# Pool-engine wait handling before the indirect DMAs of the MoE gather and scatter loop

A Trainium2 kernel in raw Bass, reviewed for correctness before it was run.

## The reference

~~~python
import jax
import jax.numpy as jnp
from jax import lax
import numpy as np
D_MODEL = 1024
BATCH = 1
SEQ = 512
DEPTH = 1
CHUNK = 64
N_META = 16
PAD_FRONT = (-N_META) % CHUNK
CONV_DIM = D_MODEL
CONV_WIDTH = 31
M_HEADS = 4
M_DV = D_MODEL // M_HEADS
M_DK = M_DV // 2
M_DIM = M_HEADS * M_DV
QK_SCALE = M_DK ** -0.5
N_EXPERTS = 32
TOP_K = 4
D_FF = D_MODEL
SWIGLU_ALPHA = 1.702
SWIGLU_LIMIT = 7.0
MOE_BLOCK = 128
NORM_EPS = 1e-5
NEG_GATE = -1.0e4
GLU_OFF = 0
Q_OFF = GLU_OFF + 2 * CONV_DIM
K_OFF = Q_OFF + M_HEADS * M_DK
V_OFF = K_OFF + M_HEADS * M_DK
I_OFF = V_OFF + M_DIM
F_OFF = I_OFF + M_HEADS
O_OFF = F_OFF + M_HEADS
GC_OFF = O_OFF + M_DIM
GM_OFF = GC_OFF + D_MODEL
N_IN = GM_OFF + D_MODEL
kernel_name = 'hybrid_conformer_mlstm_moe_block'
def rms_norm(x, g):
    xf = x.astype(jnp.float32)
    y = xf * lax.rsqrt(jnp.mean(xf * xf, axis=-1, keepdims=True) + NORM_EPS)
    return (y * g.astype(jnp.float32)).astype(x.dtype)
def layer_norm(x, g, b):
    xf = x.astype(jnp.float32)
    mu = jnp.mean(xf, axis=-1, keepdims=True)
    var = jnp.mean(jnp.square(xf - mu), axis=-1, keepdims=True)
    y = (xf - mu) * lax.rsqrt(var + NORM_EPS)
    return (y * g.astype(jnp.float32) + b.astype(jnp.float32)).astype(x.dtype)
def conformer_conv(zc, dw_w, dw_b, ln_g, ln_b, pw_w, pw_b):
    a, gate = jnp.split(zc, 2, axis=-1)
    y = a * jax.nn.sigmoid(gate)
    y = lax.conv_general_dilated(
        y, dw_w[:, None, :].astype(y.dtype), window_strides=(1,),
        padding=[(CONV_WIDTH - 1, 0)], dimension_numbers=('NWC', 'WIO', 'NWC'),
        feature_group_count=CONV_DIM) + dw_b
    y = jax.nn.silu(layer_norm(y, ln_g, ln_b))
    return y @ pw_w + pw_b
def mlstm_chunkwise(q, k, v, ig, lf):
    bsz, nh, length, dk = q.shape
    dv = v.shape[-1]
    nc = length // CHUNK
    q = q.reshape(bsz, nh, nc, CHUNK, dk)
    k = k.reshape(bsz, nh, nc, CHUNK, dk)
    v = v.reshape(bsz, nh, nc, CHUNK, dv)
    ig = ig.reshape(bsz, nh, nc, CHUNK)
    b = jnp.cumsum(lf.reshape(bsz, nh, nc, CHUNK), axis=-1)
    g = b[..., -1]
    a = g[..., None] - b + ig
    m_loc = jnp.max(a, axis=-1)
    w = jnp.exp(a - m_loc[..., None])
    c_loc = jnp.einsum('bhcs,bhcsv,bhcsk->bhcvk', w, v, k)
    n_loc = jnp.einsum('bhcs,bhcsk->bhck', w, k)
    def step(carry, inp):
        c_st, n_st, m_st = carry
        c_l, n_l, m_l, g_c = inp
        m_new = jnp.maximum(g_c + m_st, m_l)
        s_old = jnp.exp(g_c + m_st - m_new)
        s_loc = jnp.exp(m_l - m_new)
        c_new = s_old[..., None, None] * c_st + s_loc[..., None, None] * c_l
        n_new = s_old[..., None] * n_st + s_loc[..., None] * n_l
        return (c_new, n_new, m_new), (c_st, n_st, m_st)
    init = (jnp.zeros((bsz, nh, dv, dk), jnp.float32),
            jnp.zeros((bsz, nh, dk), jnp.float32),
            jnp.zeros((bsz, nh), jnp.float32))
    xs = (jnp.moveaxis(c_loc, 2, 0), jnp.moveaxis(n_loc, 2, 0),
          jnp.moveaxis(m_loc, 2, 0), jnp.moveaxis(g, 2, 0))
    _, (c_prev, n_prev, m_prev) = lax.scan(step, init, xs)
    c_prev = jnp.moveaxis(c_prev, 0, 2)
    n_prev = jnp.moveaxis(n_prev, 0, 2)
    m_prev = jnp.moveaxis(m_prev, 0, 2)
    causal = jnp.tril(jnp.ones((CHUNK, CHUNK), dtype=bool))
    d_log = jnp.where(causal, b[..., :, None] - b[..., None, :] + ig[..., None, :], -jnp.inf)
    inter_log = b + m_prev[..., None]
    m_t = jnp.maximum(inter_log, jnp.max(d_log, axis=-1))
    s = jnp.einsum('bhctk,bhcsk->bhcts', q, k) * jnp.exp(d_log - m_t[..., None])
    inter_sc = jnp.exp(inter_log - m_t)
    num = (jnp.einsum('bhcts,bhcsv->bhctv', s, v)
           + inter_sc[..., None] * jnp.einsum('bhctk,bhcvk->bhctv', q, c_prev))
    den = jnp.sum(s, axis=-1) + inter_sc * jnp.einsum('bhctk,bhck->bhct', q, n_prev)
    h = num / jnp.maximum(jnp.abs(den), jnp.exp(-m_t))[..., None]
    return h.reshape(bsz, nh, length, dv)
def mlstm_branch(z, norm_g, out_w):
    bsz, length, _ = z.shape
    def to_heads(cols, dh):
        return cols.reshape(bsz, length, M_HEADS, dh).transpose(0, 2, 1, 3).astype(jnp.float32)
    q = to_heads(z[..., Q_OFF:K_OFF], M_DK) * QK_SCALE
    k = to_heads(z[..., K_OFF:V_OFF], M_DK)
    v = to_heads(z[..., V_OFF:I_OFF], M_DV)
    ig = z[..., I_OFF:F_OFF].astype(jnp.float32).transpose(0, 2, 1)
    lf = jax.nn.log_sigmoid(z[..., F_OFF:O_OFF].astype(jnp.float32)).transpose(0, 2, 1)
    pad4 = ((0, 0), (0, 0), (PAD_FRONT, 0), (0, 0))
    pad3 = pad4[:3]
    h = mlstm_chunkwise(jnp.pad(q, pad4), jnp.pad(k, pad4), jnp.pad(v, pad4),
                        jnp.pad(ig, pad3, constant_values=NEG_GATE), jnp.pad(lf, pad3))
    h = h[:, :, PAD_FRONT:].transpose(0, 2, 1, 3)
    h = h * lax.rsqrt(jnp.mean(h * h, axis=-1, keepdims=True) + NORM_EPS)
    h = h.reshape(bsz, length, M_DIM) * norm_g.astype(jnp.float32)
    o = jax.nn.sigmoid(z[..., O_OFF:GC_OFF])
    return (o * h.astype(z.dtype)) @ out_w
def moe_ffn(xt, router_w, router_b, w1, b1, w2, b2):
    n_tok, d = xt.shape
    logits = xt.astype(jnp.float32) @ router_w.astype(jnp.float32) + router_b.astype(jnp.float32)
    top_val, top_idx = lax.top_k(logits, TOP_K)
    gates = jax.nn.softmax(top_val, axis=-1).astype(xt.dtype)
    n_asg = n_tok * TOP_K
    flat_e = top_idx.reshape(-1)
    order = jnp.argsort(flat_e)
    sorted_e = flat_e[order]
    counts = jnp.bincount(flat_e, length=N_EXPERTS)
    padded = (counts + MOE_BLOCK - 1) // MOE_BLOCK * MOE_BLOCK
    grp_start = jnp.cumsum(counts) - counts
    pad_end = jnp.cumsum(padded)
    pad_start = pad_end - padded
    dest_sorted = (pad_start[sorted_e] + jnp.arange(n_asg) - grp_start[sorted_e]).astype(jnp.int32)
    n_blocks = -(-n_asg // MOE_BLOCK) + N_EXPERTS
    slot_tok = jnp.full((n_blocks * MOE_BLOCK,), n_tok, jnp.int32).at[dest_sorted].set(
        (order // TOP_K).astype(jnp.int32))
    blk_e = jnp.minimum(jnp.searchsorted(pad_end, jnp.arange(n_blocks) * MOE_BLOCK, side='right'),
                        N_EXPERTS - 1)
    x_ext = jnp.concatenate([xt, jnp.zeros((1, d), xt.dtype)], axis=0)
    xs = x_ext[slot_tok].reshape(n_blocks, MOE_BLOCK, d)
    def expert_block(args):
        xb, e = args
        hcat = xb @ w1[e] + b1[e]
        h_glu, h_lin = jnp.split(hcat, 2, axis=-1)
        h_glu = jnp.minimum(h_glu, SWIGLU_LIMIT)
        h_lin = jnp.clip(h_lin, -SWIGLU_LIMIT, SWIGLU_LIMIT)
        act = h_glu * jax.nn.sigmoid(SWIGLU_ALPHA * h_glu) * (h_lin + 1.0)
        return act @ w2[e] + b2[e]
    ys = lax.map(expert_block, (xs, blk_e)).reshape(n_blocks * MOE_BLOCK, d)
    dest = jnp.zeros((n_asg,), jnp.int32).at[order].set(dest_sorted).reshape(n_tok, TOP_K)
    return jnp.einsum('nk,nkd->nd', gates, ys[dest])
def setup_inputs(seed: int = 0) -> dict:
    key = jax.random.key(seed)
    ks = jax.random.split(key, 24)
    D = D_MODEL
    nrm = jax.random.normal
    b_in = 0.02 * nrm(ks[4], (DEPTH, N_IN), jnp.float32)
    b_in = b_in.at[:, F_OFF:O_OFF].add(jnp.linspace(3.0, 6.0, M_HEADS))
    return {
        'x': nrm(ks[0], (BATCH, SEQ, D), jnp.float32),
        'meta_tokens': nrm(ks[1], (N_META, D), jnp.float32),
        'norm_mix_g': 1.0 + 0.02 * nrm(ks[2], (DEPTH, D), jnp.float32),
        'w_in': nrm(ks[3], (DEPTH, D, N_IN), jnp.float32) * D ** -0.5,
        'b_in': b_in,
        'conv_dw_w': nrm(ks[5], (DEPTH, CONV_WIDTH, CONV_DIM), jnp.float32) * CONV_WIDTH ** -0.5,
        'conv_dw_b': 0.02 * nrm(ks[6], (DEPTH, CONV_DIM), jnp.float32),
        'conv_ln_g': 1.0 + 0.02 * nrm(ks[7], (DEPTH, CONV_DIM), jnp.float32),
        'conv_ln_b': 0.02 * nrm(ks[8], (DEPTH, CONV_DIM), jnp.float32),
        'conv_pw_w': nrm(ks[9], (DEPTH, CONV_DIM, D), jnp.float32) * CONV_DIM ** -0.5,
        'conv_pw_b': 0.02 * nrm(ks[10], (DEPTH, D), jnp.float32),
        'mlstm_norm_g': 1.0 + 0.02 * nrm(ks[11], (DEPTH, M_DIM), jnp.float32),
        'mlstm_out_w': nrm(ks[12], (DEPTH, M_DIM, D), jnp.float32) * M_DIM ** -0.5,
        'w_out': nrm(ks[13], (DEPTH, D, D), jnp.float32) * D ** -0.5,
        'norm_ffn_g': 1.0 + 0.02 * nrm(ks[14], (DEPTH, D), jnp.float32),
        'router_w': nrm(ks[15], (DEPTH, D, N_EXPERTS), jnp.float32) * D ** -0.5,
        'router_b': 0.01 * nrm(ks[16], (DEPTH, N_EXPERTS), jnp.float32),
        'expert_w1': nrm(ks[17], (DEPTH, N_EXPERTS, D, 2 * D_FF), jnp.float32) * D ** -0.5,
        'expert_b1': 0.02 * nrm(ks[18], (DEPTH, N_EXPERTS, 2 * D_FF), jnp.float32),
        'expert_w2': nrm(ks[19], (DEPTH, N_EXPERTS, D_FF, D), jnp.float32) * D_FF ** -0.5,
        'expert_b2': 0.02 * nrm(ks[20], (DEPTH, N_EXPERTS, D), jnp.float32),
        'final_norm_g': 1.0 + 0.02 * nrm(ks[21], (D,), jnp.float32),
    }
def reference(x, meta_tokens, norm_mix_g, w_in, b_in, conv_dw_w, conv_dw_b, conv_ln_g, conv_ln_b,
              conv_pw_w, conv_pw_b, mlstm_norm_g, mlstm_out_w, w_out, norm_ffn_g, router_w, router_b,
              expert_w1, expert_b1, expert_w2, expert_b2, final_norm_g):
    bsz, seq, d = x.shape
    meta = jnp.broadcast_to(meta_tokens.astype(x.dtype)[None], (bsz, N_META, d))
    h = jnp.concatenate([meta, x], axis=1)
    for l in range(DEPTH):
        u = rms_norm(h, norm_mix_g[l])
        z = u @ w_in[l] + b_in[l]
        conv_out = conformer_conv(z[..., GLU_OFF:Q_OFF], conv_dw_w[l], conv_dw_b[l], conv_ln_g[l],
                                  conv_ln_b[l], conv_pw_w[l], conv_pw_b[l])
        mlstm_out = mlstm_branch(z, mlstm_norm_g[l], mlstm_out_w[l])
        g_conv = jax.nn.sigmoid(z[..., GC_OFF:GM_OFF])
        g_mlstm = jax.nn.sigmoid(z[..., GM_OFF:N_IN])
        h = h + (g_conv * conv_out + g_mlstm * mlstm_out) @ w_out[l]
        u2 = rms_norm(h, norm_ffn_g[l])
        h = h + moe_ffn(u2.reshape(-1, d), router_w[l], router_b[l], expert_w1[l], expert_b1[l],
                        expert_w2[l], expert_b2[l]).reshape(h.shape)
    return rms_norm(h, final_norm_g)[:, N_META:]
_drawn_inputs = setup_inputs
def setup_inputs(seed=0):
    import zlib
    import numpy as np
    out = dict(_drawn_inputs(seed))
    spreads = {}
    factors = {'expert_b1': 5.495, 'expert_b2': 6.268, 'final_norm_g': 2.746}
    for name, (base, spread) in spreads.items():
        noise = np.random.default_rng([zlib.crc32(name.encode()), seed]).standard_normal(out[name].shape)
        drawn = base * np.exp(spread * noise) if base else spread * noise
        out[name] = jnp.asarray(drawn.astype(out[name].dtype))
    for name, factor in factors.items():
        out[name] = (out[name] * factor).astype(out[name].dtype)
    return out
~~~

## The kernel before

This version passed the check below.

Parts that the change does not touch are left out, as marked.

~~~python
import concourse.bass as bass
from concourse import mybir
from contextlib import ExitStack
import numpy as np
F32 = mybir.dt.float32
F32R = mybir.dt.float32r
BF16 = mybir.dt.bfloat16
I32 = mybir.dt.int32
U32 = mybir.dt.uint32
ACT = mybir.ActivationFunctionType
ALU = mybir.AluOpType
AX = mybir.AxisListType
P = 128
D = 1024
SEQ = 512
META = 16
NT = META + SEQ
HALF = NT // 2
KT = D // P
TT = SEQ // P
HEADS = 4
DV = D // HEADS
DK = DV // 2
VW = DV + 1
CHUNKS = TT + 1
CONV_W = 31
PADL = CONV_W - 1 - META
CIN = PADL + NT
QK_SCALE = DK ** -0.5
EPS = 1e-5
NE = 32
TOPK = 4
DFF = D
ALPHA = 1.702
LIMIT = 7.0
GRP = 256
GT = GRP // P
MASKED = 1.0e30
GATE_OFF = D
Q_OFF = 2 * D
K_OFF = Q_OFF + HEADS * DK
V_OFF = K_OFF + HEADS * DK
I_OFF = V_OFF + D
F_OFF = I_OFF + HEADS
O_OFF = F_OFF + HEADS
GC_OFF = O_OFF + D
GM_OFF = GC_OFF + D
F_ROW = 32
W_ROW, FLOOR_ROW = 32, 64
ROWS = 96
GLU_PAIR, QK_PAIR, V_PAIR, SIG_PAIR, PW_PAIR, OW_PAIR, WO_PAIR = 0, 4, 6, 8, 14, 16, 18
B_A, B_Q, B_SIG, LN_G, LN_B, PW_B, MN_G, DW_B = 0, 16, 24, 48, 56, 64, 72, 80
VEC_ROWS = 88
SLOTS = 96
TG = SLOTS // 32
CG = 4
PASSES = -(-SEQ // SLOTS)
NONE = 1 << 14
RING = 12
W1C = KT
RC = DFF * 2
def chunk_span(c):
    return (0, META) if c == 0 else (META + P * (c - 1), META + P * c)
def hybrid_block(nc, x, meta_tokens, norm_mix_g, w_in, b_in, conv_dw_w, conv_dw_b, conv_ln_g, conv_ln_b,
# ... lines 65 to 67 left out
    with ctx:
        def sem(name):
            return ctx.enter_context(nc.semaphore(name))
# ... lines 71 to 87 left out
        gates = at("gates", [P, 3 * KT, SEQ], F32, gates_at)
        top[0] += 2 * chan
        conv_in, _ = take("conv_in", [P, KT, CIN])
        u_lo, u_lo_at = take("u_lo", [P, KT, NT], F32R)
        conv, conv_at = take("conv", [P, KT, SEQ])
        q_sb, q_at = take("q_sb", [P, HEADS, SEQ])
        k_sb, _ = take("k_sb", [P, HEADS, NT])
        v_sb, v_at = take("v_sb", [P, TT, HEADS, VW])
        v_meta, _ = take("v_meta", [META, HEADS, VW])
        ring_end = top[0]
        probs, probs_at = take("probs", [P, HEADS, SEQ])
        state, state_at = take("state", [P, HEADS, VW])
        kw_sb, kw_at = take("kw_sb", [P, HEADS, DK])
        h_tok, h_tok_at = take("h_tok", [P, HEADS, DV])
        cols, _ = take("cols", [P, CHUNKS, ROWS])
        decay, _ = take("decay", [P, HEADS, TT])
        ident, _ = take("ident", [P, P])
        mean_w, _ = take("mean_w", [P, P])
        maskpos, _ = take("maskpos", [P, P])
        taps, _ = take("taps", [P, KT, CONV_W])
        vec, _ = take("vec", [P, VEC_ROWS])
        small, _ = take("small", [P, 64])
        assert top[0] <= limit, (top[0], limit)
        x_sb = at("x_sb", [P, TT, D], F32, gates_at)
        g_bc = at("g_bc", [P, D], F32, gates_at + chan)
        meta_sb = at("meta_sb", [META, D], F32, gates_at + chan + size([P, D]))
        square_out = at("square_out", [P, D], F32, gates_at + chan + 2 * size([P, D]))
        vec_rows = at("vec_rows", [VEC_ROWS, P], F32, conv_at)
        tap_rows = at("tap_rows", [CONV_W, D], F32, conv_at + size([P, P]))
        wif = at("wif", [P, KT, P], F32, v_at)
        wif_hi = at("wif_hi", [P, KT, P], F32R, v_at + size([P, KT, P]))
        wif_lo = at("wif_lo", [P, KT, P], F32R, v_at + 2 * size([P, KT, P]))
        rows_at, row = v_at + 3 * size([P, KT, P]), size([HEADS, NT])
        i_row = at("i_row", [HEADS, NT], F32, rows_at)
        f_row = at("f_row", [HEADS, NT], F32, rows_at + row)
        t_row = at("t_row", [HEADS, NT], F32, rows_at + 2 * row)
        keep_row = at("keep_row", [HEADS, NT], F32, q_at)
        b_row = at("b_row", [HEADS, NT], F32, q_at + row)
        e_row = at("e_row", [HEADS, NT], F32, q_at + 2 * row)
        sg = at("sg", [P, 2, HALF], F32, probs_at)
        vb_bc = at("vb_bc", [P, D], F32, probs_at + size([P, D]))
        gate_rows = at("gate_rows", [P, NT], F32, state_at)
        m_row = at("m_row", [HEADS, NT], F32, kw_at)
        inter_row = at("inter_row", [HEADS, NT], F32, kw_at + row)
        squares = at("squares", [P, KT, SEQ], F32, u_hi_at)
        rstd_bc = at("rstd_bc", [P, SEQ], F32, stage_at)
        silu_hi = at("silu_hi", [P, KT, SEQ], F32R, u_hi_at)
        silu_lo = at("silu_lo", [P, KT, SEQ], F32R, conv_at)
        h_hi = at("h_hi", [P, KT, SEQ], F32R, u_lo_at)
        h_lo = at("h_lo", [P, KT, SEQ], F32R, gates_at + chan)
        mix_hi = at("mix_hi", [P, KT, SEQ], F32R, u_hi_at)
        mix_lo = at("mix_lo", [P, KT, SEQ], F32R, gates_at)
        h_res = at("h_res", [P, TT, D], F32, probs_at)
        GC, OG, GM = 0, KT, 2 * KT
        chunk = size([P, RC])
        w1_ring = [at(f"w1_ring{c}", [P, 2, DFF], F32, ring_end - chunk * (c + 1)) for c in range(W1C)]
        w2_ring = [at(f"w2_ring{c}", [P, 2, D], F32, ring_end - chunk * (W1C + c + 1)) for c in range(RING - W1C)]
        assert ring_end - chunk * RING >= gates_at + chan
        low = [gates_at + chan]
        def under_ring(name, shape, dt=F32):
            off = low[0]
            low[0] += size(shape, dt)
            assert low[0] <= ring_end - chunk * RING
            return at(name, shape, dt, off)
        w_router = under_ring("w_router", [P, KT, NE])
        logits = under_ring("logits", [P, TT, NE])
        rb_bc = under_ring("rb_bc", [P, NE])
        top = under_ring("top", [P, TT, 8])
        top_idx = under_ring("top_idx", [P, TT, 8], U32)
        gate_w = under_ring("gate_w", [P, TT, TOPK])
        expert_f = under_ring("expert_f", [P, TT, TOPK])
        gate_sum = under_ring("gate_sum", [P, TT])
        n_passes = under_ring("n_passes", [P, 1], I32)
        count_max = under_ring("count_max", [P, 1])
        over = under_ring("over", [P, 8])
        ffn_at = [stage_at]
        def in_stage(name, shape, dt=F32):
            off = ffn_at[0]
            ffn_at[0] += size(shape, dt)
            return at(name, shape, dt, off)
        u2 = in_stage("u2", [P, 2, D])
        u2T = in_stage("u2T", [P, KT, P])
        gf_bc = in_stage("gf_bc", [P, D])
        assert ffn_at[0] <= stage_at + 2 * size([P, KT, GRP])
        one_hot = in_stage("one_hot", [P, TT * TOPK, NE])
        picked = in_stage("picked", [P, TT * TOPK, NE])
        mask = in_stage("mask", [P, TT, NE], BF16)
        place = in_stage("place", [P, TT * TOPK])
        dest = in_stage("dest", [P, TT * TOPK], I32)
        code = in_stage("code", [P, TT * TOPK], I32)
        expert_id = in_stage("expert_id", [P, NE])
        earlier = in_stage("earlier", [P, P], BF16)
        all_ones = in_stage("all_ones", [P, P], BF16)
        steps96 = in_stage("steps96", [P, PASSES - 1])
        no_code = in_stage("no_code", [SLOTS, PASSES * NE], I32)
        group_of = in_stage("group_of", [P, 1])
        token_of = in_stage("token_of", [SLOTS, PASSES * NE + 1], I32)
        row_of = in_stage("row_of", [P, TG, PASSES * NE + 1], I32)
        token_now = in_stage("token_now", [SLOTS, 1], I32)
        row_now = in_stage("row_now", [P, TG], I32)
        xs = in_stage("xs", [SLOTS, D])
        xT = in_stage("xT", [P, KT, SLOTS])
        hid = in_stage("hid", [P, TG, 2 * GRP])
        sig = in_stage("sig", [P, TG, GRP])
        act_v = in_stage("act_v", [P, TG, GRP])
        actT = in_stage("actT", [P, KT, SLOTS])
        y_out = in_stage("y_out", [P, TG, GRP])
        bias1 = in_stage("bias1", [P, 2, GRP])
        bias2 = in_stage("bias2", [P, GRP])
        last_g = in_stage("last_g", [P, D])
        assert ffn_at[0] <= gates_at + chan
        y_in = at("y_in", [P, TT, TOPK, D], F32, ring_end - TT * TOPK * size([P, D]))
        u2_dram = nc.dram_tensor("u2_rows", [SEQ, D], F32).ap()
        y_dram = nc.dram_tensor("y_rows", [SEQ * TOPK * CG, GRP], F32).ap()
        table = nc.dram_tensor("slot_table", [PASSES * SLOTS * NE, 1], I32).ap()
        square_sum = small[:, 0:5]
        row_rstd = small[:, 5:10]
        minus_half = small[:, 10:11]
        if_bias = small[:, 11:12]
        m_prev = small[0:HEADS, 12:17]
        minus_m_end = small[0:HEADS, 17:22]
        den_inv = small[:, 22:26]
        head_square = small[:, 26:30]
        head_rstd = small[:, 30:34]
        head_scale = small[:, 34:38]
        q_bias = small[:, 38:42]
        h_square = small[:, 42:46]
        h_rstd = small[:, 46:50]
        f_square = small[:, 50:54]
        f_rstd = small[:, 54:58]
        banks = ctx.enter_context(nc.psum_tensor("banks", [P, 8, 512], F32)).ap()
        x_in = [sem(f"x_in{i}") for i in range(TT)]
        meta_in, g_in, vecs_in, ifw_in, vb_in = sem("meta_in"), sem("g_in"), sem("vecs_in"), sem("ifw_in"), sem("vb_in")
        consts_made, ifw_zeroed = sem("consts_made"), sem("ifw_zeroed")
        squared, rstd_made, scaled = sem("squared"), sem("rstd_made"), sem("scaled")
        u_transposed, u_hi_made, u_lo_made = sem("u_transposed"), sem("u_hi_made"), sem("u_lo_made")
        vecs_transposed, vecs_made = sem("vecs_transposed"), sem("vecs_made")
        ifw_hi_made, ifw_lo_made, if_mm, if_rows = sem("ifw_hi_made"), sem("ifw_lo_made"), sem("if_mm"), sem("if_rows")
        w_in_sem = [sem("w_loaded0"), sem("w_loaded1")]
        w_hi_made = [sem("w_hi_made0"), sem("w_hi_made1")]
        w_lo_made = [sem("w_lo_made0"), sem("w_lo_made1")]
        mm_done = sem("mm_done")
        glu_sig = sem("glu_sig")
        glu_out = [sem("glu_out0"), sem("glu_out1")]
        qk_out, v_out = sem("qk_out"), sem("v_out")
        sig_out = [sem(f"sig_out{t}") for t in range(4)]
        conv_step, dve_step, act_step, pool_step = sem("conv_step"), sem("dve_step"), sem("act_step"), sem("pool_step")
        abs_f, softplus, a_rows, m_rows, gate_rows_made = sem("abs_f"), sem("softplus"), sem("a_rows"), sem("m_rows"), sem("gate_rows_made")
        ln_mm, centered, squares_made, var_made, rstd_bc_made = sem("ln_mm"), sem("centered"), sem("squares_made"), sem("var_made"), sem("rstd_bc_made")
        normed, silu_made, silu_hi_made, silu_lo_made = sem("normed"), sem("silu_made"), sem("silu_hi_made"), sem("silu_lo_made")
        cols_mm, cols_made = sem("cols_mm"), sem("cols_made")
# ... lines 239 to 247 left out
        moe_consts, mask_made, dest_made, table_set, table_written = sem("moe_consts"), sem("mask_made"), sem("dest_made"), sem("table_set"), sem("table_written")
        table_in, tables_made, passes_made, shifted, gate_exp = sem("table_in"), sem("tables_made"), sem("passes_made"), sem("shifted"), sem("gate_exp")
        ring_in = [sem(f"ring_in{c}") for c in range(RING)]
        ring_used = [sem(f"ring_used{c}") for c in range(RING)]
# ... lines 252 to 256 left out
        PAIR_TICKS = 8
# ... lines 258 to 270 left out
        SIG_OFFS = (GC_OFF, O_OFF, GM_OFF)
# ... lines 272 to 350 left out
            for i in range(TT):
                sp.dma_start(y_in[:, i], y_dram.rearrange("(i p r) n -> i p (r n)", i=TT, p=P)[i].rearrange(
                    "p (k d) -> p k d", k=TOPK)).then_inc(y_loaded[i], 16)
            for i in range(TT):
                sp.wait_ge(out_made, i + 1)
                sp.dma_start(out[0, P * i:P * (i + 1), :], h_res[:, i]).then_inc(stored, 16)
            sp.wait_ge(stored, 16 * TT)
        @block.gpsimd
        def _(pool):
            steps = [0]
            def chain(ins):
                steps[0] += 1
                ins.then_inc(pool_step, 1)
                pool.wait_ge(pool_step, steps[0])
            nc.gpsimd.memset(minus_half, -0.5).then_inc(mm_done, PAIR_TICKS)
            nc.gpsimd.memset(wif, 0.0).then_inc(ifw_zeroed, 1)
            nc.gpsimd.memset(ident, 0.0)
            chain(nc.gpsimd.memset(maskpos, 0.0))
            nc.gpsimd.affine_select(out=ident, in_=ident, compare_op=ALU.not_equal, fill=1.0, base=0,
                                    pattern=[[-1, P]], channel_multiplier=1).then_inc(consts_made, 1)
            nc.gpsimd.affine_select(out=maskpos, in_=maskpos, compare_op=ALU.is_ge, fill=MASKED, base=0,
                                    pattern=[[1, P]], channel_multiplier=-1).then_inc(consts_made, 1)
            nc.gpsimd.memset(mean_w, 1.0 / D).then_inc(consts_made, 1)
            nc.gpsimd.memset(conv_in[:, :, 0:PADL], 0.0).then_inc(consts_made, 1)
            nc.gpsimd.memset(gate_rows, 0.0).then_inc(consts_made, 1)
            nc.gpsimd.memset(keep_row, 1.0).then_inc(consts_made, 1)
            pool.wait_ge(ifw_zeroed, 1)
            with nc.allow_non_contiguous_dma(reason="4 columns of each row"):
                for off, col in ((I_OFF, 0), (F_OFF, F_ROW)):
                    pool.dma_start(wif[:, :, col:col + HEADS],
                                   w_in[0].rearrange("(k p) n -> p k n", p=P)[:, :, off:off + HEADS]).then_inc(ifw_in, 16)
            def rstd(rows, sums, to, n, done=None):
                chain(nc.gpsimd.tensor_scalar(to, sums, 1.0 / n, EPS, ALU.mult, ALU.add))
                ins = nc.gpsimd.tensor_tensor(to, to, minus_half[0:rows].to_broadcast([rows, to.shape[1]]), ALU.pow)
                if done is None:
                    chain(ins)
                else:
                    ins.then_inc(done, 1)
            for i in range(CHUNKS):
                rows = P if i < TT else META
                pool.wait_ge(squared, i + 1)
                rstd(rows, square_sum[0:rows, i:i + 1], row_rstd[0:rows, i:i + 1], D, rstd_made)
            pool.wait_ge(ifw_hi_made, 1)
            nc.gpsimd.tensor_tensor(wif_lo, wif, wif_hi.bitcast(F32), ALU.subtract).then_inc(ifw_lo_made, 1)
            def split_pair(n):
                for s in range(2):
                    pool.wait_ge(w_hi_made[s], n + 1)
                    pool.wait_ge(mm_done, pair_tick(n, 8 if s else 2) - PAIR_TICKS)
                    nc.gpsimd.tensor_tensor(w_lo[:, s], stage[:, s], w_hi[:, s].bitcast(F32),
                                            ALU.subtract).then_inc(w_lo_made[s], 1)
            with pool.Fori(0, PW_PAIR) as n:
                split_pair(n)
            for t in range(KT):
                pool.wait_ge(sig_out[t % 4], OG // 4 + t // 4 + 1)
                og = gates[:, OG + t]
                nc.gpsimd.tensor_scalar(og, og, vec[:, MN_G + t:MN_G + t + 1], None, ALU.mult).then_inc(og_made, 1)
            split_pair(PW_PAIR)
            pool.wait_ge(var_made, 1)
            chain(nc.gpsimd.tensor_scalar(squares[:, KT - 1], squares[:, KT - 1], EPS, None, ALU.add))
            nc.gpsimd.tensor_tensor(squares[:, KT - 1], squares[:, KT - 1], minus_half.to_broadcast([P, SEQ]),
                                    ALU.pow).then_inc(rstd_bc_made, 1)
            for i in range(TT):
                pool.wait_ge(h_squared, HEADS * (i + 1))
                rstd(P, head_square, head_rstd, DV)
                nc.gpsimd.tensor_tensor(head_scale, head_rstd, den_inv, ALU.mult).then_inc(h_scaled, 1)
            with pool.Fori(PW_PAIR + 1, WO_PAIR + 2) as n:
                split_pair(n)
            pool.wait_ge(mm_done, pair_tick(WO_PAIR + 1, 8))
            nc.gpsimd.memset(no_code, NONE).then_inc(moe_consts, 1)
            nc.gpsimd.iota(code, [[TOPK * P, TT], [1, TOPK]], base=0, channel_multiplier=TOPK)
            nc.gpsimd.iota(expert_id, [[1, NE]], base=0, channel_multiplier=0, allow_small_or_imprecise_dtypes=True)
            chain(nc.gpsimd.iota(steps96, [[SLOTS, PASSES - 1]], base=SLOTS, channel_multiplier=0, allow_small_or_imprecise_dtypes=True))
            for g in range(CG):
                chain(nc.gpsimd.memset(group_of[32 * g:32 * (g + 1)], float(g)))
            nc.gpsimd.memset(all_ones, 1.0)
            nc.gpsimd.memset(token_of, NONE)
            nc.gpsimd.memset(row_of, NONE)
            nc.gpsimd.memset(xs, 0.0)
            chain(nc.gpsimd.memset(earlier, 1.0))
            nc.gpsimd.affine_select(out=earlier, in_=earlier, compare_op=ALU.is_gt, fill=0.0, base=0,
                                    pattern=[[1, P]], channel_multiplier=-1).then_inc(moe_consts, 1)
            for i in range(TT):
                pool.wait_ge(squared, CHUNKS + i + 1)
                rstd(P, h_square[:, i:i + 1], h_rstd[:, i:i + 1], D, rstd_made)
            pool.wait_ge(table_set, 16)
            pool.wait_ge(dest_made, 1)
            for m in range(TT * TOPK):
                pool.indirect_dma_start(out=table, out_offset=bass.IndirectOffsetOnAxis(ap=dest[:, m:m + 1], axis=0),
                                        in_=code[:, m:m + 1], in_offset=None).then_inc(table_written, 16)
            pool.wait_ge(tables_made, 2)
            for i in range(TT):
                pool.wait_ge(u2_stored[i], 16)
            IDX = 2
            def gather(n):
                nc.gpsimd.tensor_copy(token_now, token_of[:, bass.ds(n, 1)]).then_inc(idx_step, 1)
                pool.wait_ge(idx_step, n * IDX + 1)
                pool.wait_ge(tables_made, 2)
                pool.indirect_dma_start(out=xs, out_offset=None, in_=u2_dram,
                                        in_offset=bass.IndirectOffsetOnAxis(ap=token_now, axis=0),
                                        bounds_check=last_token, oob_is_err=False).then_inc(xs_in, 16)
            last_token = pool.to_reg(SEQ - 1)
            last_row = pool.to_reg(SEQ * TOPK * CG - 1)
            gather(0)
            passes = pool.value_load(n_passes[0:1, 0:1], min_val=1, max_val=PASSES)
            with pool.Fori(0, passes) as q:
                with pool.Fori(0, NE) as e:
                    n = q * NE + e
                    pool.wait_ge(y_stored, n * (16 * TG))
                    nc.gpsimd.tensor_copy(row_now, row_of[:, :, bass.ds(n, 1)].rearrange("p t o -> p (t o)")).then_inc(idx_step, 1)
                    pool.wait_ge(xs_used, n + 1)
                    gather(n + 1)
                    for t in range(TG):
                        pool.wait_ge(y_made, n * TG + (t + 1))
                        pool.wait_ge(tables_made, 2)
                        pool.indirect_dma_start(out=y_dram, out_offset=bass.IndirectOffsetOnAxis(ap=row_now[:, t:t + 1], axis=0),
                                                in_=y_out[:, t], in_offset=None, bounds_check=last_row,
                                                oob_is_err=False).then_inc(y_stored, 16)
            for i in range(TT):
                pool.wait_ge(squared, CHUNKS + TT + i + 1)
                rstd(P, f_square[:, i:i + 1], f_rstd[:, i:i + 1], D, rstd_made)
        def u2T_part(act, i):
            for f in range(2):
                act.wait_ge(u2_mm, 2 * i + f + 1)
                if i:
                    act.wait_ge(logits_mm, i)
                nc.scalar.activation(u2T[:, 4 * f:4 * f + 4], banks[:, 4 + f].rearrange("p (k t) -> p k t", t=P),
                                     ACT.Copy).then_inc(u2T_made, 1)
        @block.scalar
        def _(act):
            steps = [0]
            def chain(ins):
                steps[0] += 1
                ins.then_inc(act_step, 1)
                act.wait_ge(act_step, steps[0])
            act.dma_start(g_bc, norm_mix_g.to_broadcast([P, D])).then_inc(g_in, 16)
            b2 = b_in[0]
            rows = [(B_A, b2[0:V_OFF], V_OFF // P), (B_SIG, b2[GC_OFF:GC_OFF + D], KT), (B_SIG + KT, b2[O_OFF:O_OFF + D], KT),
                    (B_SIG + 2 * KT, b2[GM_OFF:GM_OFF + D], KT), (LN_G, conv_ln_g[0], KT), (LN_B, conv_ln_b[0], KT),
                    (PW_B, conv_pw_b[0], KT), (MN_G, mlstm_norm_g[0], KT), (DW_B, conv_dw_b[0], KT)]
            for r, src, n in rows:
                act.dma_start(vec_rows[r:r + n], src.rearrange("(r c) -> r c", c=P)).then_inc(vecs_in, 16)
            act.dma_start(tap_rows, conv_dw_w[0]).then_inc(vecs_in, 16)
            with nc.allow_non_contiguous_dma(reason="8 biases"):
                for r, off in ((0, I_OFF), (F_ROW, F_OFF)):
                    act.dma_start(if_bias[r:r + HEADS], b2[off:off + HEADS].rearrange("(r c) -> r c", c=1)).then_inc(vecs_in, 16)
            n_vecs = len(rows) + 3
            act.dma_start(vb_bc, b_in[:, V_OFF:V_OFF + D].to_broadcast([P, D])).then_inc(vb_in, 16)
            def split_hi(n, s):
                act.wait_ge(w_in_sem[s], 16 * (n + 1))
                act.wait_ge(mm_done, pair_tick(n, 8 if s else 2) - PAIR_TICKS)
                nc.scalar.activation(w_hi[:, s], stage[:, s], ACT.Copy).then_inc(w_hi_made[s], 1)
            for i in range(CHUNKS):
                n = P if i < TT else META
                act.wait_ge(x_in[i] if i < TT else meta_in, 16)
                src = x_sb[:, i] if i < TT else meta_sb
                if i:
                    act.wait_ge(squared, i)
                nc.scalar.activation(square_out[0:n], src, ACT.Square, accum_out=square_sum[0:n, i:i + 1]).then_inc(squared, 1)
            act.wait_ge(vecs_transposed, 1)
            nc.scalar.activation(vec, banks[:, 4, 0:VEC_ROWS], ACT.Copy).then_inc(vecs_made, 1)
            act.wait_ge(vecs_transposed, 2)
            nc.scalar.activation(taps, banks[:, 5, 0:KT * CONV_W].rearrange("p (k w) -> p k w", w=CONV_W), ACT.Copy).then_inc(vecs_made, 1)
            act.wait_ge(vecs_made, 1)
            nc.scalar.activation(q_bias, vec[:, B_Q:B_Q + HEADS], ACT.Copy, scale=QK_SCALE).then_inc(vecs_made, 1)
            act.wait_ge(ifw_in, 32)
            nc.scalar.activation(wif_hi, wif, ACT.Copy).then_inc(ifw_hi_made, 1)
            for j in range(2 * TT + 1):
                act.wait_ge(u_transposed, j + 1)
                i, h = j // 2, j % 2
                dst, src = (u_hi[:, 4 * h:4 * h + 4, META + P * i:META + P * (i + 1)], banks[:, j % 4].rearrange("p (k t) -> p k t", t=P)) \
                    if i < TT else (u_hi[:, :, 0:META], banks[:, j % 4, 0:KT * META].rearrange("p (k t) -> p k t", t=META))
                nc.scalar.activation(dst, src, ACT.Copy).then_inc(u_hi_made, 1)
            split_hi(0, 0)
            split_hi(0, 1)
            act.wait_ge(if_mm, 1)
            act.wait_ge(vecs_in, 16 * n_vecs)
            for h in range(2):
                span = slice(HALF * h, HALF * (h + 1))
                nc.scalar.activation(f_row[:, span], banks[F_ROW:F_ROW + HEADS, 6 + h, 0:HALF], ACT.Identity,
                                     bias=if_bias[F_ROW:F_ROW + HEADS]).then_inc(if_rows, 1)
                nc.scalar.activation(i_row[:, span], banks[0:HEADS, 6 + h, 0:HALF], ACT.Identity,
                                     bias=if_bias[0:HEADS]).then_inc(if_rows, 1)
            act.wait_ge(abs_f, 1)
            chain(nc.scalar.activation(e_row, t_row, ACT.Exp, scale=-1.0))
            nc.scalar.activation(t_row, e_row, ACT.Ln, bias=1.0).then_inc(softplus, 1)
            act.wait_ge(m_rows, 1)
            for c in range(CHUNKS):
                a, b = chunk_span(c)
                nc.scalar.activation(gate_rows[W_ROW:W_ROW + HEADS, a:b], gate_rows[0:HEADS, a:b], ACT.Exp,
# ... lines 540 to 971 left out
        def _(dve):
# ... lines 973 to 1000 left out
            chain(nc.vector.scalar_tensor_tensor(out=f_row, in0=f_row, scalar=0.0, in1=t_row, op0=ALU.min, op1=ALU.subtract))
            chain(nc.vector.tensor_tensor_scan(b_row, keep_row, f_row, 0.0, ALU.mult, ALU.add))
            chain(nc.vector.tensor_tensor(gate_rows[0:HEADS], i_row, b_row, ALU.subtract))
            chain(nc.vector.memset(m_prev[:, 0:1], 0.0))
            for c in range(CHUNKS):
# ... lines 1006 to 1008 left out
                if c + 1 < CHUNKS:
                    chain(nc.vector.tensor_tensor(m_prev[:, c + 1:c + 2], b_row[:, b - 1:b], m_row[:, b - 1:b], ALU.add))
            chain(nc.vector.tensor_scalar(minus_m_end, m_row[:, META - 1::P], -1.0, None, ALU.mult))
            nc.vector.tensor_tensor(b_row, b_row, m_row, ALU.add).then_inc(m_rows, 1)
            def conv_tile(ct):
                src, dst = conv_in[:, bass.ds(ct, 1), :], conv[:, bass.ds(ct, 1), :]
                nc.vector.tensor_scalar(dst, src[:, :, 0:SEQ], taps[:, bass.ds(ct, 1), 0], vec[:, bass.ds(ct + DW_B, 1)],
                                        ALU.mult, ALU.add).then_inc(conv_step, 1)
                for w in range(1, CONV_W):
                    dve.wait_ge(conv_step, ct * CONV_W + w)
                    nc.vector.scalar_tensor_tensor(out=dst, in0=src[:, :, w:w + SEQ], scalar=taps[:, bass.ds(ct, 1), w], in1=dst,
                                                   op0=ALU.mult, op1=ALU.add).then_inc(conv_step, 1)
            dve.wait_ge(vecs_made, 3)
            with dve.Fori(0, 4) as j:
                for c in range(GT):
                    for h in range(2):
                        dve.wait_ge(glu_sig, 4 * j + (2 * c + h + 1))
                        nc.vector.scalar_tensor_tensor(
                            out=conv_in[:, bass.ds(2 * j + c, 1), PADL + HALF * h:PADL + HALF * (h + 1)],
                            in0=banks[:, 4 * c + h:4 * c + h + 1, 0:HALF], scalar=vec[:, bass.ds(2 * j + c, 1)], in1=sg[:, h:h + 1],
                            op0=ALU.add, op1=ALU.mult).then_inc(glu_out[c], 1)
                dve.wait_ge(glu_out[0], 2 * j + 2)
                conv_tile(j)
            def take_v(j):
                if j == 0:
                    dve.wait_ge(vb_in, 16)
                for i in range(TT + 1):
                    dve.wait_ge(mm_done, pair_tick(V_PAIR + j, 3 + i + (i == TT)))
                    n, dst = (P, v_sb[:, i]) if i < TT else (META, v_meta)
                    nc.vector.tensor_tensor(dst[:, 2 * j:2 * j + 2, 0:DV], banks[0:n, i].rearrange("p (h v) -> p h v", v=DV),
                                            vb_bc[0:n, 512 * j:512 * (j + 1)].rearrange("p (h v) -> p h v", v=DV),
                                            ALU.add).then_inc(v_out, 1)
            dve.wait_ge(glu_out[1], 8)
            with dve.Fori(4, 6) as ct:
# ... lines 1043 to 1063 left out
            def update_state(c):
                for h in range(HEADS):
# ... lines 1066 to 1069 left out
                    else:
                        dve.wait_ge(h_mm, HEADS * (c - 1) + h + 1)
                        nc.vector.scalar_tensor_tensor(out=state[:, h], in0=state[:, h], scalar=decay[:, h, c - 1:c], in1=src,
                                                       op0=ALU.mult, op1=ALU.add).then_inc(state_out, 1)
            update_state(0)
            for i in range(TT):
# ... lines 1076 to 1102 left out
            for j in range(2):
                for t in range(4):
                    dve.wait_ge(mm_done, pair_tick(PW_PAIR + j, (1 + t) if t < 2 else 3 * t - 1))
                    g = gates[:, GC + 4 * j + t]
                    nc.vector.scalar_tensor_tensor(out=g, in0=banks[:, 4 + t], scalar=vec[:, PW_B + 4 * j + t:PW_B + 4 * j + t + 1],
                                                   in1=g, op0=ALU.add, op1=ALU.mult).then_inc(pw_out, 1)
            for j in range(2):
                for t in range(4):
# ... lines 1111 to 1114 left out
                    dve.wait_ge(ow_out, n + 1)
                    nc.vector.tensor_tensor(g, g, m, ALU.add).then_inc(mixed, 1)
                    dve.wait_ge(mix_hi_made, n + 1)
                    nc.vector.tensor_tensor(mix_lo[:, n], g, mix_hi[:, n].bitcast(F32), ALU.subtract).then_inc(mix_lo_made, 1)
            dve.wait_ge(res_in, 16)
            for j in range(2):
                for i in range(TT):
                    dve.wait_ge(mm_done, pair_tick(WO_PAIR + j, 3 + i if i < TT - 1 else 8))
                    r = h_res[:, i, 512 * j:512 * (j + 1)]
                    nc.vector.tensor_tensor(r, r, banks[:, 4 * (1 - j) + i], ALU.add).then_inc(wo_out, 1)
            dve.wait_ge(gf_in, 16)
            for i in range(TT):
# ... lines 1127 to 1130 left out
            for i in range(TT):
                dve.wait_ge(logits_mm, i + 1)
                nc.vector.tensor_tensor(logits[:, i], banks[:, 6 + i % 2, 0:NE], rb_bc, ALU.add).then_inc(routed, 1)
                dve.wait_ge(routed, i + 1)
                chain(nc.vector.max(top[:, i], logits[:, i]))
# ... lines 1136 to 1138 left out
            TK = TT * TOPK
# ... lines 1140 to 1142 left out
            with nc.allow_low_precision(reason="ones and zeros"):
                nc.vector.tensor_reduce(mask, one_hot.rearrange("p (i k) e -> p i e k", k=TOPK), axis=AX.X, op=ALU.add).then_inc(mask_made, 1)
            nc.vector.tensor_tensor(gate_w, top[:, :, 0:TOPK], top[:, :, 0:1].to_broadcast([P, TT, TOPK]), ALU.subtract).then_inc(shifted, 1)
            dve.wait_ge(place_mm, 1)
            chain(nc.vector.tensor_tensor(picked.rearrange("p (i k) e -> p i k e", k=TOPK), one_hot.rearrange("p (i k) e -> p i k e", k=TOPK),
                                          banks[:, 7, 0:TT * NE].rearrange("p (i e) -> p i e", e=NE).unsqueeze(2).to_broadcast([P, TT, TOPK, NE]),
                                          ALU.mult))
            chain(nc.vector.tensor_reduce(place, picked, axis=AX.X, op=ALU.add))
            nc.vector.scalar_tensor_tensor(out=dest, in0=place, scalar=float(NE), in1=chosen, op0=ALU.mult, op1=ALU.add).then_inc(dest_made, 1)
            chain(nc.vector.reduce_max(count_max, banks[:, 7, TT * NE:(TT + 1) * NE], axis=AX.X))
            chain(nc.vector.tensor_scalar(over[:, 0:PASSES - 1], steps96, count_max, None, ALU.is_lt))
            chain(nc.vector.tensor_reduce(count_max, over[:, 0:PASSES - 1], axis=AX.X, op=ALU.add))
            nc.vector.tensor_scalar(n_passes, count_max, 1.0, None, ALU.add).then_inc(passes_made, 1)
            dve.wait_ge(gate_exp, 1)
            chain(nc.vector.tensor_reduce(gate_sum, gate_w, axis=AX.X, op=ALU.add))
            chain(nc.vector.reciprocal(gate_sum, gate_sum))
            chain(nc.vector.tensor_tensor(gate_w, gate_w, gate_sum.unsqueeze(2).to_broadcast([P, TT, TOPK]), ALU.mult))
            dve.wait_ge(table_in, 16 * (1 + CG * TG))
            nc.vector.tensor_scalar(token_of, token_of, 2, None, ALU.arith_shift_right).then_inc(tables_made, 1)
            nc.vector.tensor_scalar(row_of, row_of, float(CG), group_of, ALU.mult, ALU.add).then_inc(tables_made, 1)
            passes = dve.value_load(n_passes[0:1, 0:1], min_val=1, max_val=PASSES)
            STEPS = 3 * TG
            with dve.Fori(0, passes) as q:
                with dve.Fori(0, NE) as e:
# ... lines 1167 to 1172 left out
                    def clamped(t):
                        dve.wait_ge(hid_mm, n * TG + (t + 1))
                        own(nc.vector.tensor_tensor(hid[:, t], banks[:, t], bias1.rearrange("p h n -> p (h n)"), ALU.add))
                        nc.vector.tensor_scalar(hid[:, t, 0:GRP], hid[:, t, 0:GRP], LIMIT, None, ALU.min).then_inc(glu_made, 1)
                        own(nc.vector.tensor_scalar(hid[:, t, GRP:2 * GRP], hid[:, t, GRP:2 * GRP], LIMIT, -LIMIT, ALU.min, ALU.max))
                    def activated(t):
                        lin = hid[:, t, GRP:2 * GRP]
                        dve.wait_ge(glu_made, n * TG + (t + 1))
                        own(nc.vector.scalar_tensor_tensor(out=lin, in0=lin, scalar=1.0, in1=hid[:, t, 0:GRP], op0=ALU.add, op1=ALU.mult))
                        dve.wait_ge(sig_made, n * TG + (t + 1))
                        nc.vector.tensor_tensor(act_v[:, t], lin, sig[:, t], ALU.mult).then_inc(act_made, 1)
# ... lines 1184 to 1193 left out
                    for t in range(TG):
                        dve.wait_ge(y_mm, n * TG + (t + 1))
                        nc.vector.tensor_tensor(y_out[:, t], banks[:, 3 + t, 0:GRP], bias2, ALU.add).then_inc(y_made, 1)
            for i in range(TT):
                dve.wait_ge(y_loaded[i], 16)
                for j in range(TOPK):
                    ins = nc.vector.scalar_tensor_tensor(out=h_res[:, i], in0=y_in[:, i, j], scalar=gate_w[:, i, j:j + 1], in1=h_res[:, i],
                                                         op0=ALU.mult, op1=ALU.add)
                    if j < TOPK - 1:
                        chain(ins)
# ... lines 1204 to 1208 left out
_INS = ['x', 'meta_tokens', 'norm_mix_g', 'w_in', 'b_in', 'conv_dw_w', 'conv_dw_b', 'conv_ln_g', 'conv_ln_b',
        'conv_pw_w', 'conv_pw_b', 'mlstm_norm_g', 'mlstm_out_w', 'w_out', 'norm_ffn_g', 'router_w', 'router_b',
        'expert_w1', 'expert_b1', 'expert_w2', 'expert_b2', 'final_norm_g']
_OUTS = [((1, SEQ, D), 'float32')]
def kernel(**inputs):
# ... lines 1214 to 1219 left out
    for name in _INS:
        a = _np.ascontiguousarray(inputs[name])
        arrays[f"in_{name}_dram"] = a
        args.append(nc.dram_tensor(f"in_{name}_dram", a.shape, _mybir.dt.from_np(a.dtype), kind="ExternalInput").ap())
    for i, (shape, dtype) in enumerate(_OUTS):
        dt = _mybir.dt.from_np(_np.dtype(dtype))
        args.append(nc.dram_tensor(f"out_{i}_dram", shape, dt, kind="ExternalOutput").ap())
# ... lines 1227 to 1230 left out
~~~

## The change

In the expert loop, each Pool wait with a loop-dependent value that stood before an indirect DMA was followed by a redundant constant wait on `tables_made`, so that the indirect DMA never directly followed a register-valued wait. This version replaces that constant wait with a tiny Pool `tensor_tensor` on a two-element scratch, `carrier`. The loop-dependent wait then lands on an ordinary engine instruction, and the indirect DMA follows it in the Pool stream. `carrier` is zeroed once with the other MoE constants. The instruction reads its first element and writes its second.

~~~diff
--- before.py
+++ after.py
@@ -159,8 +159,9 @@
         gate_sum = under_ring("gate_sum", [P, TT])
         n_passes = under_ring("n_passes", [P, 1], I32)
         count_max = under_ring("count_max", [P, 1])
         over = under_ring("over", [P, 8])
+        carrier = under_ring("carrier", [1, 2])
         ffn_at = [stage_at]
         def in_stage(name, shape, dt=F32):
             off = ffn_at[0]
             ffn_at[0] += size(shape, dt)
@@ -422,8 +423,9 @@
             chain(nc.gpsimd.iota(steps96, [[SLOTS, PASSES - 1]], base=SLOTS, channel_multiplier=0, allow_small_or_imprecise_dtypes=True))
             for g in range(CG):
                 chain(nc.gpsimd.memset(group_of[32 * g:32 * (g + 1)], float(g)))
             nc.gpsimd.memset(all_ones, 1.0)
+            nc.gpsimd.memset(carrier, 0.0)
             nc.gpsimd.memset(token_of, NONE)
             nc.gpsimd.memset(row_of, NONE)
             nc.gpsimd.memset(xs, 0.0)
             chain(nc.gpsimd.memset(earlier, 1.0))
@@ -443,12 +445,14 @@
             IDX = 2
             def gather(n):
                 nc.gpsimd.tensor_copy(token_now, token_of[:, bass.ds(n, 1)]).then_inc(idx_step, 1)
                 pool.wait_ge(idx_step, n * IDX + 1)
-                pool.wait_ge(tables_made, 2)
+                carry_wait()
                 pool.indirect_dma_start(out=xs, out_offset=None, in_=u2_dram,
                                         in_offset=bass.IndirectOffsetOnAxis(ap=token_now, axis=0),
                                         bounds_check=last_token, oob_is_err=False).then_inc(xs_in, 16)
+            def carry_wait():
+                nc.gpsimd.tensor_tensor(carrier[:, 1:2], carrier[:, 0:1], carrier[:, 0:1], ALU.add)
             last_token = pool.to_reg(SEQ - 1)
             last_row = pool.to_reg(SEQ * TOPK * CG - 1)
             gather(0)
             passes = pool.value_load(n_passes[0:1, 0:1], min_val=1, max_val=PASSES)
@@ -460,9 +464,9 @@
                     pool.wait_ge(xs_used, n + 1)
                     gather(n + 1)
                     for t in range(TG):
                         pool.wait_ge(y_made, n * TG + (t + 1))
-                        pool.wait_ge(tables_made, 2)
+                        carry_wait()
                         pool.indirect_dma_start(out=y_dram, out_offset=bass.IndirectOffsetOnAxis(ap=row_now[:, t:t + 1], axis=0),
                                                 in_=y_out[:, t], in_offset=None, bounds_check=last_row,
                                                 oob_is_err=False).then_inc(y_stored, 16)
             for i in range(TT):
~~~

## The check

The check is the build for the chip, then a run in the instruction-level simulator with its race detector on. The run must end, and the outputs must be finite and agree with the reference within bounds. The ways it can end:

A. it passes
B. a data race: two accesses to the same memory (SBUF, PSUM or DRAM) that nothing orders, a PSUM bank conflict among them
C. a semaphore race: a wait that different increments can meet, or an increment or clear that is not ordered with a wait and can change what the wait sees
D. deadlock or hang: instructions wait on each other for ever, whether the build finds the cycle, the simulator stops, or the run times out
E. NaN or inf turns up in an output or on the way
F. wrong values: finite, but they differ from the reference by more than the check allows
G. a read of memory that was never written or still holds another tile's data, or an access out of bounds
H. the build refuses the kernel: no space, an operand or instruction that the hardware rules do not allow, or a check of the builder such as low-precision accumulation
I. the chip stops the program with an error

## The review, before the run

**Scratch `carrier`, least trust.** The only writer after the memset is `nc.gpsimd.tensor_tensor(carrier[:, 1:2], carrier[:, 0:1], carrier[:, 0:1], ALU.add)`. It has no `then_inc`, and every call writes the same four bytes. One expert trip makes four calls: one in `gather(n + 1)` and three in `for t in range(TG)`. With one pass that is 1 + 32·4 = 129 writes.

What orders two neighbouring writes:
- From scatter t=2 of trip n to the gather call of trip n+1, two Pool copies raise `idx_step`. `pool.wait_ge(idx_step, n * IDX + 1)` then waits for the later one. By in-order completion this covers the older carrier write.
- From the gather call to scatter t=0, the only wait between is `y_made`. DVE raises it, and it does not depend on the carrier instruction.
- From t=0 to t=1 and from t=1 to t=2, again only `y_made` lies between. `y_stored` is not waited on until the next trip.

So three write-after-write pairs per trip have nothing but Pool program order. Off TensorE, the rest of the kernel does not trust program order for this. `square_out` is a discarded output rewritten by successive ACT instructions, and it gets `if i: act.wait_ge(squared, i)`. The Pool `group_of` memsets are chained one by one. The Trainium skill's GPSIMD Engine Reference says consecutive Pool instructions are not a barrier between cores. Here only partition 0 is touched, so one core does all the writes and the value is always 0. That makes the result harmless, but it does not give a race detector a semaphore edge.

**DMAs after the carrier.** Previously a wait stood directly before each indirect DMA. Now the `idx_step` or `y_made` wait stands before the carrier, and the DMA reads `token_now` or `y_out[:, t]` after it. If the wait blocks the whole Pool stream, this is safe. If it is attached to the carrier and the DMA may be issued past it, the DMA races with the copy or with DVE's `y_out` write. This is a second, smaller route to the same class.

**Dropped waits.** `tables_made` reaches 2 before `gather(0)` through the remaining `pool.wait_ge(tables_made, 2)`, and it never decreases. The removed waits were redundant as data ordering.

**Counts.** `idx_step` is 1 after `gather(0)`. Trip n adds two and reaches 2n+3, which equals (n+1)·2+1. `y_stored` adds 48 per trip against `n * (16 * TG)`. `xs_used`, `xs_in` and `y_made` are unchanged. No new semaphore, wait or increment exists, and the removed waits were already met, so there is no new deadlock or semaphore race.

**Initialisation.** `nc.gpsimd.memset(carrier, 0.0)` precedes `chain(nc.gpsimd.memset(earlier, 1.0))`, whose wait covers it in order. Element 0 is therefore written before it is read. Input and output columns differ, so there is no read-after-write or write-after-read hazard between calls.

**Space.** Unpadded, the earlier `under_ring` tiles take about 2104 bytes and `carrier` adds 8. By the sizes shown, the room under the 12×8192-byte ring is far larger, and the assert guards it.

**Reuse of the region.** Those bytes earlier belonged to `g_bc`, then `gates`, then `h_lo`. The memset comes after `pool.wait_ge(mm_done, pair_tick(WO_PAIR + 1, 8))`, by which time the `mlstm_out_w` matmuls that read `h_lo` are finished.

**Build.** A Pool fp32 add on a [1,1] SBUF operand is ordinary. Register-valued waits before a Pool `tensor_tensor` already occur in `split_pair`. `carry_wait` is defined after `gather` but before its first call.

**Numerics.** Nothing reads `carrier[:, 1:2]`, so the output values do not change.

The forecast rests on whether the detector accepts same-engine program order for two overlapping writes. The waits around other scratch outputs suggest it does not.

A 0.29, B 0.62, C 0.02, D 0.02, E 0.005, F 0.01, G 0.015, H 0.015, I 0.005

Forecast: B.

## The result

The version failed with a data race.

~~~text
RaceCondition: Single-core race (core 0)
WRITE(carrier_125) without proper synchronization with prior op WRITE(carrier_125) which is Pool instruction #135, but this WRITE is only synchronized with Pool instructions through #134.
Prior Instruction I-776 :  PL TensorTensor wait:S[idx_step]>=R[Pool_tmp_773] out=[dt.float32@carrier_125_set+1:[[2, 1], [1, 1]]] in=[dt.float32@carrier_125_set:[[2, 1], [1, 1]], dt.float32@carrier_125_set:[[2, 1], [1, 1]]] op=AluOpType.add 
Current Instruction I-783 :  PL TensorTensor wait:S[y_made]>=R[Pool_tmp_780] out=[dt.float32@carrier_125_set+1:[[2, 1], [1, 1]]] in=[dt.float32@carrier_125_set:[[2, 1], [1, 1]], dt.float32@carrier_125_set:[[2, 1], [1, 1]]] op=AluOpType.add 
~~~

## The repair

A later version passed the same check. Against the failing version:

~~~diff
--- before.py
+++ after.py
@@ -154,19 +154,19 @@
         rb_bc = under_ring("rb_bc", [P, NE])
         top = under_ring("top", [P, TT, 8])
         top_idx = under_ring("top_idx", [P, TT, 8], U32)
         gate_w = under_ring("gate_w", [P, TT, TOPK])
         expert_f = under_ring("expert_f", [P, TT, TOPK])
         gate_sum = under_ring("gate_sum", [P, TT])
         n_passes = under_ring("n_passes", [P, 1], I32)
         count_max = under_ring("count_max", [P, 1])
         over = under_ring("over", [P, 8])
-        carrier = under_ring("carrier", [1, 2])
+        carrier = under_ring("carrier", [1, 2 + TG])
         ffn_at = [stage_at]
         def in_stage(name, shape, dt=F32):
             off = ffn_at[0]
             ffn_at[0] += size(shape, dt)
             return at(name, shape, dt, off)
         u2 = in_stage("u2", [P, 2, D])
         u2T = in_stage("u2T", [P, KT, P])
         gf_bc = in_stage("gf_bc", [P, D])
         assert ffn_at[0] <= stage_at + 2 * size([P, KT, GRP])
@@ -436,42 +436,42 @@
                 rstd(P, h_square[:, i:i + 1], h_rstd[:, i:i + 1], D, rstd_made)
             pool.wait_ge(table_set, 16)
             pool.wait_ge(dest_made, 1)
             for m in range(TT * TOPK):
                 pool.indirect_dma_start(out=table, out_offset=bass.IndirectOffsetOnAxis(ap=dest[:, m:m + 1], axis=0),
                                         in_=code[:, m:m + 1], in_offset=None).then_inc(table_written, 16)
             pool.wait_ge(tables_made, 2)
             for i in range(TT):
                 pool.wait_ge(u2_stored[i], 16)
-            IDX = 2
-            def gather(n):
+            IDX = 3 + TG
+            def gather(n, copied):
                 nc.gpsimd.tensor_copy(token_now, token_of[:, bass.ds(n, 1)]).then_inc(idx_step, 1)
-                pool.wait_ge(idx_step, n * IDX + 1)
-                carry_wait()
+                pool.wait_ge(idx_step, copied)
+                carry_wait(0)
                 pool.indirect_dma_start(out=xs, out_offset=None, in_=u2_dram,
                                         in_offset=bass.IndirectOffsetOnAxis(ap=token_now, axis=0),
                                         bounds_check=last_token, oob_is_err=False).then_inc(xs_in, 16)
-            def carry_wait():
-                nc.gpsimd.tensor_tensor(carrier[:, 1:2], carrier[:, 0:1], carrier[:, 0:1], ALU.add)
+            def carry_wait(i):
+                nc.gpsimd.tensor_tensor(carrier[:, 1 + i:2 + i], carrier[:, 0:1], carrier[:, 0:1], ALU.add).then_inc(idx_step, 1)
             last_token = pool.to_reg(SEQ - 1)
             last_row = pool.to_reg(SEQ * TOPK * CG - 1)
-            gather(0)
+            gather(0, 1)
             passes = pool.value_load(n_passes[0:1, 0:1], min_val=1, max_val=PASSES)
             with pool.Fori(0, passes) as q:
                 with pool.Fori(0, NE) as e:
                     n = q * NE + e
                     pool.wait_ge(y_stored, n * (16 * TG))
                     nc.gpsimd.tensor_copy(row_now, row_of[:, :, bass.ds(n, 1)].rearrange("p t o -> p (t o)")).then_inc(idx_step, 1)
                     pool.wait_ge(xs_used, n + 1)
-                    gather(n + 1)
+                    gather(n + 1, n * IDX + 4)
                     for t in range(TG):
                         pool.wait_ge(y_made, n * TG + (t + 1))
-                        carry_wait()
+                        carry_wait(1 + t)
                         pool.indirect_dma_start(out=y_dram, out_offset=bass.IndirectOffsetOnAxis(ap=row_now[:, t:t + 1], axis=0),
                                                 in_=y_out[:, t], in_offset=None, bounds_check=last_row,
                                                 oob_is_err=False).then_inc(y_stored, 16)
             for i in range(TT):
                 pool.wait_ge(squared, CHUNKS + TT + i + 1)
                 rstd(P, f_square[:, i:i + 1], f_rstd[:, i:i + 1], D, rstd_made)
         def u2T_part(act, i):
             for f in range(2):
                 act.wait_ge(u2_mm, 2 * i + f + 1)
~~~

## Which parts matter

Each of these was run through the same check:

- only the part of the repair at lines 163 to 163 (from `carrier = under_ring("carrier", [1, 2])`) of the failing version: failed with a data race, as before
- the repair without its part at lines 163 to 163 (from `carrier = under_ring("carrier", [1, 2])`) of the failing version: was refused by the build ("IndexError: slice (Some(2), Some(3), None) for dimension 1 is out of range [0, 2] for [1, 2] /   line 1231, in kernel: hybrid_block(nc, *args) /   line 359, in hybrid_block: @block.gpsimd")

## Why

**The fault.** Every call of `carry_wait` ran the same statement, `nc.gpsimd.tensor_tensor(carrier[:, 1:2], carrier[:, 0:1], carrier[:, 0:1], ALU.add)`. Each call wrote the same cell, and none raised a semaphore. One expert trip makes four such writes: one in `gather(n + 1)`, then one for each of the three scatters.

**The message.** Both named instructions are Pool `TensorTensor` writes of `carrier_125_set+1`.
- The prior one carries `wait:S[idx_step]>=R[Pool_tmp_773]`. Its limit is in a register, so it is the write in the loop's `gather(n + 1)`; `gather(0)` waits for the constant 1.
- The current one carries `wait:S[y_made]>=R[Pool_tmp_780]`, so it is a scatter write. The first scatter write after a gather is t=0.
- Between the two in Pool order stand the gather's indirect DMA and `pool.wait_ge(y_made, n * TG + (t + 1))`. DVE raises `y_made`, and that increment does not depend on the carrier write.

The last Pool increment waited for is that of the `token_now` copy, through `idx_step`. This fits the text: synchronised through #134, while the prior write is #135. The message does not name #134, so reading it as that copy is an inference. The trip is not stated either.

By the same reading t=0 to t=1 and t=1 to t=2 are also unordered. The reported error shows only one pair.

**The repair.** The write becomes `carrier[:, 1 + i:2 + i]`. The gather uses column 1, and the scatters use columns 2, 3 and 4. The four writes of one trip no longer overlap, which removes the reported pair.

Reuse in the next trip is ordered by `idx_step`:
- `gather(0, 1)` adds two: the copy and the carrier write.
- Each trip adds 3 + TG = 6: the `row_now` copy, the `token_now` copy, the gather's carrier write and three scatter writes.
- Trip n therefore starts at 6n + 2. After its two copies the count is 6n + 4, which is the limit in `gather(n + 1, n * IDX + 4)`.
- Meeting that limit takes every earlier carrier write's increment, so the rewrite of each column is ordered.

The `copied` argument is needed with these counts. The old form would ask for 6(n + 1) + 1 = 6n + 7 when only 6n + 4 can have been raised, and the Pool would hang (not run).

This cures the overlap and orders the reuse. It does not merely silence the check.

**The runs of parts.** Widening to `[1, 2 + TG]` alone fails with the race as before, because every call still writes column 1. The rest without the widening is refused, since the slice from 2 to 3 leaves a tile of width 2. The widening is thus required by the new columns but cures nothing alone.

**Not settled.** No run separates the columns from the added `.then_inc(idx_step, 1)` and its counts. In the old code the next trip's `idx_step` wait was met by copies later in Pool order than the old carrier writes. Separate columns with the wider tile and the old counts might therefore pass (not run). Increments on one shared column would leave no wait on `idx_step` between gather and t=0, so they should still race (not run).

## On a chip

This particular race should do no harm on a chip: every carrier write stores 0.0 + 0.0, nothing reads the written column, and the tile sits on partition 0 alone. The Trainium skill's GPSIMD Engine Reference gives partitions 0 to 15 to a single Q7 core, so the hazard it describes between different cores does not arise here. This rests on the code and that page; no chip run is shown.

## The review in hindsight

The review was right, and its list of neighbouring writes decided it. The step "From the gather call to scatter t=0, the only wait between is `y_made`" names exactly the pair in the tool's message. The comparison with `if i: act.wait_ge(squared, i)` for the discarded `square_out` supported the view that Pool program order would not satisfy the detector.

It also separated the ordered pair from the unordered ones: scatter t=2 to the next gather is covered by `pool.wait_ge(idx_step, n * IDX + 1)`, while the three pairs inside a trip are not.

One suspicion did not hold for this check. The review gave "a second, smaller route" in which the DMA races past a wait attached to the carrier. The message shows that the wait is indeed attached to the `TensorTensor`. The repaired version keeps the DMA directly after the carrier with no wait between, and it passes, so the checker does not object to that order. Whether a chip holds the DMA back behind the carrier's wait is not shown here.

## What to carry to other kernels

When a helper instruction off TensorE is added only to hold a wait, treat its discarded output as a real buffer: list consecutive writes of it and find the wait or explicit drain that orders each pair. A wait on another engine's progress orders nothing about the helper's own earlier write unless that progress depends on it, and the race check here did not accept program order alone for two overlapping Pool writes. If each call gets its own cell, still check that a counted wait or an explicit drain orders the reuse in the next trip. Recount every limit on a semaphore when new instructions increment it.
